# A change to a kernel

A Trainium2 kernel in raw Bass. Each change is traced through the code before it is run; then its result is given, and at the end why.

## The inputs

From the reference program:

~~~python
D_MODEL = 1024
BATCH = 1
SEQ = 1024
DEPTH = 1
MIX_WIDTH = D_MODEL // 2
HG_KEY_DIM = 128
HG_HEADS = MIX_WIDTH // HG_KEY_DIM
HG_VAL_DIM = MIX_WIDTH // HG_HEADS
HG_KEY_WIDTH = HG_HEADS * HG_KEY_DIM
HG_WIDTH = HG_HEADS * HG_VAL_DIM
HG_CHUNK = 64
DIFF_HEAD_DIM = 64
DIFF_HEADS = MIX_WIDTH // (2 * DIFF_HEAD_DIM)
DIFF_QK_WIDTH = DIFF_HEADS * 2 * DIFF_HEAD_DIM
DIFF_V_WIDTH = DIFF_HEADS * 2 * DIFF_HEAD_DIM
Q_BLOCK = 128
IN_WIDTH = 2 * HG_KEY_WIDTH + 2 * HG_WIDTH + 2 * DIFF_QK_WIDTH + 2 * DIFF_V_WIDTH + 2 * D_MODEL
RMS_EPS = 1e-6
kernel_name = "hybrid_hgrn2_diffattn_gated_block"
_drawn_inputs = setup_inputs
def setup_inputs(seed: int = 0) -> dict:
    key = jax.random.key(seed)
    ks = jax.random.split(key, 20)
    f32 = jnp.float32
    n = lambda k, shape, s: jax.random.normal(k, shape, f32) * s
    return {
        "x": n(ks[0], (BATCH, SEQ, D_MODEL), 1.0),
        "c": n(ks[1], (BATCH, D_MODEL), 1.0),
        "w_ada": n(ks[2], (DEPTH, D_MODEL, 3 * D_MODEL), D_MODEL ** -0.5),
        "b_ada": n(ks[3], (DEPTH, 3 * D_MODEL), 0.01),
        "g_pre": 1.0 + n(ks[4], (DEPTH, D_MODEL), 0.02),
        "g_post": 1.0 + n(ks[5], (DEPTH, D_MODEL), 0.02),
        "w_in": n(ks[6], (DEPTH, D_MODEL, IN_WIDTH), D_MODEL ** -0.5),
        "lb_logits": n(ks[7], (DEPTH + 1, HG_KEY_WIDTH), 0.5),
        "hg_norm_gain": 1.0 + n(ks[8], (DEPTH, HG_WIDTH), 0.02),
        "lambda_q1": n(ks[9], (DEPTH, DIFF_HEAD_DIM), 0.1),
        "lambda_k1": n(ks[10], (DEPTH, DIFF_HEAD_DIM), 0.1),
        "lambda_q2": n(ks[11], (DEPTH, DIFF_HEAD_DIM), 0.1),
        "lambda_k2": n(ks[12], (DEPTH, DIFF_HEAD_DIM), 0.1),
        "diff_norm_gain": 1.0 + n(ks[13], (DEPTH, DIFF_V_WIDTH), 0.02),
        "w_branch_a": n(ks[14], (DEPTH, HG_WIDTH, D_MODEL), HG_WIDTH ** -0.5),
        "w_branch_b": n(ks[15], (DEPTH, DIFF_V_WIDTH, D_MODEL), DIFF_V_WIDTH ** -0.5),
        "w_out": n(ks[16], (DEPTH, D_MODEL, D_MODEL), D_MODEL ** -0.5),
    }
def setup_inputs(seed=0):
    import zlib
    import numpy as np
    out = dict(_drawn_inputs(seed))
    spreads = {}
    factors = {'b_ada': 3.826,
     'g_pre': 3.243,
     'g_post': 13.595,
     'hg_norm_gain': 31.342,
     'lambda_q1': 27.691,
     'lambda_k1': 41.558,
     'lambda_k2': 37.352,
     'diff_norm_gain': 38.007,
     'lambda_q2': 8.0}
    for name, (base, spread) in spreads.items():
        noise = np.random.default_rng([zlib.crc32(name.encode()), seed]).standard_normal(out[name].shape)
        drawn = base * np.exp(spread * noise) if base else spread * noise
        out[name] = __import__('jax').numpy.asarray(drawn.astype(out[name].dtype))
    for name, factor in factors.items():
        out[name] = (out[name] * factor).astype(out[name].dtype)
    return out
~~~

## The kernel

This version passes the check below. Parts that the changes do not touch are left out, as marked.

~~~python
from contextlib import ExitStack
import numpy as np
import concourse.bass as bass
from concourse import mybir
ALU = mybir.AluOpType
ACT = mybir.ActivationFunctionType
AX_X = mybir.AxisListType.X
F32 = mybir.dt.float32
F32R = mybir.dt.float32r
I32 = mybir.dt.int32
P = 128
D = 1024
S = 1024
KT = D // P
NT = S // P
HALF = 512
HEADS = 4
MIX = 512
LEVELS = [1, 2, 4, 8, 16, 32, 64]
EPS = 1e-6
LAM_INIT = 0.8 - 0.6 * 1.0
NEG = -1e30
BIG = 2.0 ** 64
DOWN = 2.0 ** -8
UP = 2.0 ** 16
RS = 2.0 ** -12
OVER = P / (RS * 2.0 ** 128)
RS_HALF = 2.0 ** -6
HEAD_KINDS = ["f", "q", "i", "hg", "dq", "dk", "dv", "dg"]
BASE = {"q": 0, "f": 512, "i": 1024, "hg": 1536, "dq": 2048, "dk": 2560, "dv": 3072, "dg": 3584,
        "ma": 4096, "mb": 5120}
SLOTS = 2 * len(HEAD_KINDS)
ROUNDS = HEADS + 2
TILES = ROUNDS * SLOTS // 2
BY_DVE = {"hg", "dq", "dk", "dg"}
def kind_of(j):
    r, k = divmod(j, len(HEAD_KINDS))
    if r < HEADS:
        return HEAD_KINDS[k], BASE[HEAD_KINDS[k]] + P * r
    name = "ma" if r == HEADS else "mb"
    return name, BASE[name] + P * k
def dve_reads(g):
    return sum(kind_of(n // 2)[0] in BY_DVE for n in range(g))
def units(r, s, v):
    out = []
    a = r - 1
    att = 0 <= a < HEADS
    rec = r < HEADS
    if v == 0:
        if att and s < 2:
            out.append(("ssa", a, s))
        if att and 2 <= s <= 9:
            out.append(("pv", a, s - 2))
        if att and 1 <= s <= 8:
            out.append(("tr", a, 2 * (s - 1)))
        if att and s <= 7:
            out.append(("qk", a, s))
        if att and s in (10, 11):
            out.append(("ssb", a, s - 10))
        if rec:
            out += {10: [("vt", r, 0)], 11: [("vt", r, 1)], 12: [("lev", r, 8)], 13: [("kt", r, 1)],
                    14: [("dvt", r, 0), ("st", r, 1)], 15: [("o", r, 0)]}.get(s, [])
    else:
        if att and 5 <= s <= 8:
            out.append(("tr", a, 2 * (s - 1) + 1))
        if rec:
            out += {4: [("lev", r, 0)], 5: [("lev", r, 1)], 6: [("lev", r, 2)], 7: [("lev", r, 3)],
                    8: [("lev", r, 4)], 9: [("lev", r, 5)], 10: [("lev", r, 6)], 11: [("lev", r, 7)],
                    12: [("kt", r, 0)], 13: [("st", r, 0)], 14: [("dvt", r, 1)], 15: [("o", r, 1)]}.get(s, [])
        if r >= HEADS and (r, s) != (HEADS, 0):
            n = SLOTS * (r - HEADS) + s - 1
            out.append(("br", 0, n))
    return out
def all_units():
    out = [u for r in range(ROUNDS) for s in range(SLOTS) for v in range(2) for u in units(r, s, v)]
    return out + [("br", 0, 2 * SLOTS - 1)]
ORDER = all_units()
AT = {u: n for n, u in enumerate(ORDER)}
BANK_Y = {"ssa": "act", "pv": "act", "vt": "act", "kt": "act", "o": "act", "lev": "dve", "st": "dve", "br": "dve"}
BANK_X = {"tr": "act", "dvt": "act", "ssb": "act"}
def before(u, names):
    return sum(x[0] in names for x in ORDER[:AT[u]])
def y_act(u):
    return before(u, [k for k, e in BANK_Y.items() if e == "act"])
def y_dve(u):
    return before(u, [k for k, e in BANK_Y.items() if e == "dve"])
def x_act(u):
    return before(u, list(BANK_X))
def build(nc, x, c, w_ada, b_ada, g_pre, g_post, w_in, lb_logits, hg_norm_gain, lambda_q1, lambda_k1,
          lambda_q2, lambda_k2, diff_norm_gain, w_branch_a, w_branch_b, w_out, out):
    ctx = ExitStack()
    with ctx:
        BLOCK = 4096
        START = 16512
        def block_at(name, at, n=1, dt=F32, shape=None):
            return nc.alloc_sbuf_tensor_at(name, shape or [P, n * 1024], dt, offset=START + int(at * BLOCK))
        h_hi = block_at("h_hi", 0, 8, F32R)
        h_lo = block_at("h_lo", 8, 8, F32R)
        ada = block_at("ada", 0, 16)
        oa = block_at("oa", 16, 4)
        ob = block_at("ob", 20, 4)
# ... lines 102 to 107 left out
        kt = block_at("kt", 32)
# ... lines 109 to 111 left out
        gate_a = block_at("gate_a", 36)
        stage = block_at("stage", 37)
        gate_b = block_at("gate_b", 38)
        y = block_at("y", 30, 8)
        f2 = block_at("f2", 50, 1, F32, [P, HALF])
        q_st = [block_at(f"q_st{m}", 39 + m, 1, F32R) for m in range(2)]
        k_hh = [block_at(f"k_hh{m}", 41 + m, 1, F32R) for m in range(2)]
# ... lines 119 to 121 left out
        p1 = block_at("p1", 48)
        at = block_at("at", 49)
        x_in = block_at("x_in", 31, 8)
        x_t = block_at("x_t", 39, 8)
        acc = block_at("acc", 16, 2)
        h_tmp = [block_at(f"h_tmp{n}", 18 + n) for n in range(2)]
        sq_x = block_at("sq_x", 20)
        y_hi = [block_at(f"y_hi{m}", 39 + m, 1, F32R) for m in range(8)]
        y_lo = [block_at(f"y_lo{m}", 47 + m if m < 3 else (16 + m - 3 if m < 7 else 38), 1, F32R) for m in range(8)]
        wo_raw = block_at("wo_raw", 30, 8)
        wo_hi = block_at("wo_hi", 0, 8, F32R)
        wo_lo = block_at("wo_lo", 8, 8, F32R)
        small_at = [START + 50 * BLOCK + 2048]
        def small(name, n, dt=F32):
            t = nc.alloc_sbuf_tensor_at(name, [P, n], dt, offset=small_at[0])
            small_at[0] += 4 * ((n + 7) // 8 * 8)
            return t
# ... lines 139 to 143 left out
        def col(n):
            used[0] += n
            return cols[:, used[0] - n:used[0]]
# ... lines 147 to 149 left out
        mod_s, mod_b, mod_1 = col(KT), col(KT), col(KT)
        gain_a, gain_b = col(HEADS), col(HEADS)
# ... lines 152 to 155 left out
        mx, nm, den, rden, c1 = col(2), col(4), col(4), col(2), col(1)
        ss_o, r_o, t_o = col(NT), col(NT), col(1)
        assert used[0] <= 256
        wb_even = nc.alloc_sbuf_tensor_at("wb_even", [P, HALF], F32, offset=small_at[0])
        masks = [small(f"mask{n}", 64) for n in range(len(LEVELS))]
        wb_odd = [block_at("wb_odd_a", 37.5, 1, F32, [P, HALF]), block_at("wb_odd_b", 38, 1, F32, [P, HALF])]
        lam_in = block_at("lam_in", 47, 1, F32, [P, 4, 64])
        ada_g = block_at("ada_g", 39, 8)
        acc_g = block_at("acc_g", 47)
# ... lines 165 to 169 left out
        pj = [ctx.enter_context(nc.psum_tensor(f"pj{n}", [P, HALF], F32)) for n in range(2)]
        sp = ctx.enter_context(nc.psum_tensor("sp", [P, 2, 1024], F32))
        bx = ctx.enter_context(nc.psum_tensor("bx", [P, HALF], F32))
        by = ctx.enter_context(nc.psum_tensor("by", [P, HALF], F32))
        def sem(name):
            return ctx.enter_context(nc.semaphore(name))
# ... lines 176 to 192 left out
        s_htmp = sem("s_htmp")
        s_hhi = sem("s_hhi")
        s_h = sem("s_h")
# ... lines 196 to 202 left out
        s_proj = sem("s_proj")
        s_pa = sem("s_pa")
        s_pd = sem("s_pd")
        s_unit = {n: sem("s_u_" + n) for n in ("ssa", "pv", "tr", "ssb", "vt", "lev", "kt", "dvt", "st", "o", "br", "qk")}
        s_ya = sem("s_ya")
        s_yd = sem("s_yd")
# ... lines 209 to 217 left out
        s_rva, s_rvb = sem("s_rva"), sem("s_rvb")
        s_rta, s_rtb = sem("s_rta"), sem("s_rtb")
        s_oah = sem("s_oah")
        s_obh = sem("s_obh")
        s_wb = [sem(f"s_wb{n}") for n in range(2)]
        s_wo = [sem(f"s_wo{n}") for n in range(KT)]
        s_wohi = sem("s_wohi")
        s_wolo = sem("s_wolo")
        s_yhi = sem("s_yhi")
        s_ylo = sem("s_ylo")
# ... lines 228 to 246 left out
        nc_ok = nc.allow_non_contiguous_dma(reason="columns of small vectors")
        ctx.enter_context(nc_ok)
        block = ctx.enter_context(nc.Block())
        def wb_of(n):
            m = (n // 2) % 8
            return wb_even if m % 2 == 0 else wb_odd[n // 16]
        def tr_count(tiles):
            h, i = divmod(tiles, NT)
            return 12 * h + i + max(0, i - 4)
        @block.sync
        def _(sp_):
# ... lines 258 to 274 left out
            def load_w(j):
                _, base = kind_of(j)
                if j >= 2:
                    sp_.wait_ge(s_wlo, j - 1)
                sp_.dma_start(w_raw[j % 2][:, :].rearrange("p (k n) -> p k n", k=KT),
                              w_in_v[:, :, base:base + P]).then_inc(s_w[j % 2], 16)
            def load_wb(n):
                b, m = divmod(n // 2, 8)
                if n == 2:
                    sp_.wait_ge(s_oah, 2 * HEADS)
                if n >= 4:
                    sp_.wait_ge(s_unit["br"], n - 2)
                else:
                    sp_.wait_ge(s_upd, 8 * HEADS)
                if n == 18:
                    sp_.wait_ge(s_obh, 2 * HEADS)
                src = (w_branch_a if b == 0 else w_branch_b)[0].rearrange("(k p) n -> p k n", p=P)
                sp_.dma_start(wb_of(n)[:, :].rearrange("p (k n) -> p k n", k=4),
                              src[:, :, m * P:(m + 1) * P]).then_inc(s_wb[(n // 2) % 2], 16)
            for j in range(TILES):
                load_w(j)
                if j == 1:
                    sp_.wait_ge(s_h, KT)
                    for kt_ in range(KT):
                        sp_.dma_start(ada_g[:, kt_ * D:(kt_ + 1) * D],
                                      w_ada[0, kt_ * P:(kt_ + 1) * P, 2 * D:3 * D]).then_inc(s_agl, 16)
                r, kk = divmod(j, 8)
                if j >= HEADS * 8:
                    load_wb(2 * (j - HEADS * 8))
            for m in range(KT):
                sp_.wait_ge(s_ylo, m + 1)
                sp_.dma_start(wo_raw[:, m * D:(m + 1) * D], w_out[0, m * P:(m + 1) * P, :]).then_inc(s_wo[m], 16)
            for t in range(NT):
                if t == 0:
                    sp_.wait_ge(s_unit["br"], 32)
                if t >= 2:
                    sp_.wait_ge(s_fin, t - 1)
                sp_.dma_start(res[t % 2][:, :], x_v[t * P:(t + 1) * P, :]).then_inc(s_xr[t % 2], 16)
                if t >= 1:
                    sp_.wait_ge(s_fin, t)
# ... lines 315 to 321 left out
            def select(t, view, pattern, base, mult, fill, op=ALU.is_ge):
                pool.affine_select(out=view, in_=view, compare_op=op, fill=fill, base=base,
                                   pattern=pattern, channel_multiplier=mult).then_inc(s_const, 1)
                done[0] += 1
# ... lines 326 to 347 left out
        N_CONST = 10 + 2 + 7 + 7
        @block.tensor
        def _(pe):
            def unit_start(u):
                if u[0] in BANK_X:
                    if x_act(u):
                        pe.wait_ge(s_xa, x_act(u))
                elif u[0] in BANK_Y:
                    if y_act(u):
                        pe.wait_ge(s_ya, y_act(u))
                    if y_dve(u):
                        pe.wait_ge(s_yd, y_dve(u))
            def unit(u):
# ... lines 361 to 431 left out
                elif name == "br":
                    b, mh = divmod(n, SLOTS)
                    half = mh % 2
                    o = (oa, ob)[b]
                    pe.wait_ge((s_oah, s_obh)[b], 2 * HEADS - 1 + half)
                    pe.wait_ge(s_wb[(n // 2) % 2], 16 * (n // 4 + 1))
                    for h4 in range(HEADS):
                        last = pe.matmul(by[:, :], wb_of(n)[:, h4 * P:(h4 + 1) * P],
                                         o[:, h4 * S + half * HALF:h4 * S + (half + 1) * HALF],
                                         start=(h4 == 0), stop=(h4 == HEADS - 1))
                last.then_inc(s_unit[name], 1)
            pe.wait_ge(s_const, N_CONST)
            for n in range(2 * KT):
                kk, half = n % KT, n // KT
                pe.wait_ge(s_xn, 4 * (half + 1))
                if n >= 4:
                    pe.wait_ge(s_xt, n - 3)
# ... lines 449 to 457 left out
            for g in range(ROUNDS * SLOTS):
# ... lines 459 to 475 left out
                for kk in range(KT):
                    if kk == KT // 2:
                        for u in units(r, s, 1):
                            unit(u)
                    if g == 0:
                        pe.wait_ge(s_h, kk + 1)
                    wh, wl = (w[j % 2][:, kk * P:(kk + 1) * P] for w in (w_hi, w_lo))
                    hs = slice(kk * S + half * HALF, kk * S + (half + 1) * HALF)
                    pe.matmul(pj[g % 2][:, :], wh, h_hi[:, hs], start=(kk == 0), stop=False)
                    pe.matmul(pj[g % 2][:, :], wh, h_lo[:, hs], start=False, stop=False)
                    last = pe.matmul(pj[g % 2][:, :], wl, h_hi[:, hs], start=False, stop=(kk == KT - 1))
                last.then_inc(s_proj, 1)
            unit(("br", 0, 2 * SLOTS - 1))
            for n in range(KT):
# ... lines 490 to 511 left out
        def _(act):
# ... lines 513 to 531 left out
            for n in range(2 * KT):
                kk, half = n % KT, n // KT
                act.wait_ge(s_xtr, n + 1)
                act.activation(x_t[:, kk * S + half * HALF:kk * S + (half + 1) * HALF],
                               sp[:, (n % 4) // 2, (n % 2) * HALF:(n % 2 + 1) * HALF], ACT.Copy).then_inc(s_xt, 1)
            act.wait_ge(s_lamd, 1)
            act.activation(lam_exp, lam_sum, ACT.Exp).then_inc(s_lame, 1)
            for kk in range(KT):
                act.wait_ge(s_htmp, kk + 1)
                act.activation(h_hi[:, kk * S:(kk + 1) * S], h_tmp[kk % 2][:, :], ACT.Copy).then_inc(s_hhi, 1)
            def evict(g):
                name, _ = kind_of(g // 2)
                r, s = divmod(g, SLOTS)
                src = pj[g % 2]
                ts = slice((g % 2) * HALF, (g % 2 + 1) * HALF)
                act.wait_ge(s_proj, g + 1)
                if name == "f":
                    if r:
                        act.wait_ge(s_unit["st"], 2 * r)
                    act.activation(f[:, ts], src[:, :], ACT.Sigmoid)
                    act.activation(k[:, ts], src[:, :], ACT.Sigmoid, scale=-1.0).then_inc(s_pa, 1)
                elif name == "q":
                    if r:
                        act.wait_ge(s_unit["o"], 2 * r)
                    act.activation(q[:, ts], src[:, :], ACT.Copy).then_inc(s_pa, 1)
                elif name == "i":
                    if r:
                        act.wait_ge(s_oah, 2 * r)
                    act.activation(stage[:, ts], src[:, :], ACT.Copy).then_inc(s_pa, 1)
                elif name == "dv":
                    act.wait_ge(s_unit["vt"], 2 * (r + 1))
                    act.activation(stage[:, ts], src[:, :], ACT.Copy).then_inc(s_pa, 1)
                elif name in ("hg", "dg"):
                    if r:
                        act.wait_ge(s_oah if name == "hg" else s_obh, 2 * r)
                    act.activation((gate_a if name == "hg" else gate_b)[:, ts], src[:, :], ACT.Sigmoid).then_inc(s_pa, 1)
                elif name == "dq":
                    if r:
                        act.wait_ge(s_unit["qk"], 16 * r)
                    else:
                        act.wait_ge(s_agd, KT)
                    for m in range(2):
                        last = act.activation(q_st[m][0:64, ts], src[64 * m:64 * m + 64, :], ACT.Copy)
                    last.then_inc(s_pa, 1)
                elif name == "dk":
                    for m in range(2):
                        act.activation(k_hh[m][0:64, ts], src[64 * m:64 * m + 64, :], ACT.Copy)
                        last = act.activation(k_hh[m][64:P, ts], src[64 * m:64 * m + 64, :], ACT.Copy)
                    last.then_inc(s_pa, 1)
                else:
                    n = g - SLOTS * HEADS
                    if n:
                        act.wait_ge(s_ysum, n)
                    else:
                        act.wait_ge(s_upd, 8 * HEADS)
                    act.activation(sig[:, :], src[:, :], ACT.Sigmoid).then_inc(s_pa, 1)
            def unit(u):
                name, h, n = u
                if name == "qk":
                    i, w = n, (n + 1) * P
                    for m in range(2):
                        no = NT * h + i
                        act.wait_ge(s_max, 2 * no + m + 1)
                        if m == 0 and no >= 2:
                            act.wait_ge(s_unit["tr"], tr_count(no - 1))
                        if m == 1 and i > 0:
                            act.wait_ge(s_comb, no)
                        if m == 1 and i == 0 and h > 0:
                            act.wait_ge(s_obh, 2 * h)
                        dst = p0[i % 2] if m == 0 else p1
                        act.activation(dst[:, 0:w], sp[:, m, 0:w], ACT.Exp, bias=nm[:, 2 * (i % 2) + m:2 * (i % 2) + m + 1],
                                       scale=0.125, accum_out=den[:, 2 * (i % 2) + m:2 * (i % 2) + m + 1]).then_inc(s_exp, 1)
                elif name == "tr":
                    i, half = divmod(n, 2)
                    w = min(4, i + 1 - 4 * half) * P
                    act.wait_ge(s_unit["tr"], before(u, ["tr"]) + 1)
                    if half == 0 and NT * h + i > 0:
                        act.wait_ge(s_unit["pv"], NT * h + i)
                    act.activation(at[:, half * HALF:half * HALF + w], bx[:, 0:w], ACT.Copy).then_inc(s_xa, 1)
                elif name == "pv":
                    act.wait_ge(s_unit["pv"], NT * h + n + 1)
                    act.activation(ob[:, h * S + n * P:h * S + (n + 1) * P], by[:, 0:P], ACT.Copy).then_inc(s_ya, 1)
                elif name == "vt":
                    act.wait_ge(s_unit["vt"], 2 * h + n + 1)
                    act.activation(v_tok[:, n * HALF:(n + 1) * HALF], by[:, :], ACT.Copy).then_inc(s_ya, 1)
                elif name == "dvt":
                    act.wait_ge(s_unit["dvt"], 2 * h + n + 1)
                    act.activation(va_tok[:, n * HALF:(n + 1) * HALF], bx[:, :], ACT.Copy).then_inc(s_xa, 1)
                elif name == "kt":
                    act.wait_ge(s_unit["kt"], 2 * h + n + 1)
                    act.activation(kt[:, n * HALF:(n + 1) * HALF], by[:, :], ACT.Copy).then_inc(s_ya, 1)
                elif name == "o":
                    act.wait_ge(s_unit["o"], 2 * h + n + 1)
                    act.activation(oa[:, h * S + n * HALF:h * S + (n + 1) * HALF], by[:, :], ACT.Copy).then_inc(s_ya, 1)
                    if n == 1:
                        for z in range(2):
                            act.wait_ge(s_clipa, 2 * h + z + 1)
                            zs = slice(z * HALF, (z + 1) * HALF)
                            act.activation(stage[:, zs], stage[:, zs], ACT.Square, scale=DOWN).then_inc(s_sqa, 1)
                elif name == "ssa":
                    act.wait_ge(s_unit["ssa"], 2 * h + n + 1)
                    act.activation(stage[:, n * HALF:(n + 1) * HALF], by[:, :], ACT.Copy).then_inc(s_ya, 1)
                elif name == "ssb":
                    act.wait_ge(s_unit["ssb"], 2 * h + n + 1)
                    act.activation(p1[:, n * HALF:(n + 1) * HALF], bx[:, :], ACT.Copy).then_inc(s_xa, 1)
                elif name == "br" and n >= SLOTS and n % 2 == 1:
                    m = (n - SLOTS) // 2
                    act.wait_ge(s_ysum, n + 1)
                    if m == 0:
                        act.wait_ge(s_obh, 2 * HEADS)
                    act.activation(y_hi[m][:, :], y[:, m * S:(m + 1) * S], ACT.Copy).then_inc(s_yhi, 1)
            def root(rv, rt, buf, h, n):
                act.wait_ge(rv, 2 * h + n + 1)
                zs = slice(n * HALF, (n + 1) * HALF)
                act.activation(buf[:, zs], buf[:, zs], ACT.Sqrt).then_inc(rt, 1)
            for g in range(ROUNDS * SLOTS):
                r, s = divmod(g, SLOTS)
                if g:
                    evict(g - 1)
                for u in units(r, s, 0):
                    unit(u)
                if 1 <= r <= HEADS and s in (1, 2):
                    root(s_rva, s_rta, stage, r - 1, s - 1)
                if 1 <= r <= HEADS and s in (11, 12):
                    root(s_rvb, s_rtb, p1, r - 1, s - 11)
                for u in units(r, s, 1):
                    unit(u)
                if 1 <= r <= HEADS and s == 9:
                    for z in range(2):
                        act.wait_ge(s_clipb, 2 * (r - 1) + z + 1)
                        zs = slice(z * HALF, (z + 1) * HALF)
                        act.activation(p1[:, zs], p1[:, zs], ACT.Square, scale=DOWN).then_inc(s_sqb, 1)
            evict(ROUNDS * SLOTS - 1)
            unit(("br", 0, 2 * SLOTS - 1))
            for kk in range(KT):
                act.wait_ge(s_wo[kk], 16)
                act.activation(wo_hi[:, kk * D:(kk + 1) * D], wo_raw[:, kk * D:(kk + 1) * D], ACT.Copy).then_inc(s_wohi, 1)
            act.wait_ge(s_gb, 1)
            act.activation(gp_row[:, 0:HALF], bx[:, :], ACT.Copy)
            act.activation(gp_row[:, HALF:D], by[:, :], ACT.Copy).then_inc(s_gpr, 1)
            for t in range(NT):
                act.wait_ge(s_y2, t + 1)
# ... lines 674 to 679 left out
        def _(dve):
            seq = [0]
            def then(ins):
                seq[0] += 1
                ins.then_inc(s_dv, 1)
                dve.wait_ge(s_dv, seq[0])
# ... lines 686 to 713 left out
            then(dve.tensor_scalar(mod_1, mod_1, 1.0, None, ALU.add))
            then(dve.tensor_tensor(mod_s, mod_1, pre_col, ALU.mult))
            dve.wait_ge(s_xt, 2 * KT)
            def h_low(kk):
                dve.wait_ge(s_hhi, kk + 1)
                ks = slice(kk * S, (kk + 1) * S)
                dve.tensor_tensor(h_lo[:, ks], h_tmp[kk % 2][:, :], h_hi[:, ks].bitcast(F32), ALU.subtract).then_inc(s_h, 1)
            for kk in range(KT):
                if kk >= 2:
                    dve.wait_ge(s_h, kk - 1)
                dve.tensor_scalar(h_tmp[kk % 2][:, :], x_t[:, kk * S:(kk + 1) * S], mod_s[:, kk:kk + 1],
                                  mod_b[:, kk:kk + 1], ALU.mult, ALU.add).then_inc(s_htmp, 1)
                if kk:
                    h_low(kk - 1)
            h_low(KT - 1)
            dve.wait_ge(s_lame, 1)
            then(dve.tensor_tensor(neg_lam, lam_exp[:, 1:2], lam_exp[:, 0:1], ALU.subtract))
            then(dve.tensor_scalar(neg_lam, neg_lam, -LAM_INIT, None, ALU.add))
# ... lines 732 to 734 left out
            def evict(g):
                name, _ = kind_of(g // 2)
                r, s = divmod(g, SLOTS)
                src = pj[g % 2]
                ts = slice((g % 2) * HALF, (g % 2 + 1) * HALF)
                if name == "f":
                    dve.wait_ge(s_pa, g + 1)
                    dve.tensor_scalar(f[:, ts], f[:, ts], one_less_lb[:, r:r + 1], lb[:, r:r + 1], ALU.mult, ALU.add)
                    dve.tensor_scalar(k[:, ts], k[:, ts], one_less_lb[:, r:r + 1], None, ALU.mult).then_inc(s_f, 1)
                elif name in ("hg", "dg"):
                    dve.wait_ge(s_pa, g + 1)
                    gate = gate_a if name == "hg" else gate_b
                    dve.tensor_tensor(gate[:, ts], gate[:, ts], src[:, :], ALU.mult).then_inc(s_pd, 1)
                elif name == "dq":
                    dve.wait_ge(s_pa, g + 1)
                    for m in range(2):
                        last = dve.tensor_tensor(q_st[m][64:P, ts], src[64 * m:64 * m + 64, :],
                                                 q_st[m][0:64, ts].bitcast(F32), ALU.subtract)
                    last.then_inc(s_pd, 1)
                elif name == "dk":
                    dve.wait_ge(s_pa, g + 1)
                    for m in range(2):
                        for half in range(2):
                            hp = slice(64 * half, 64 * half + 64)
                            last = dve.tensor_tensor(k_ll[m][hp, ts], src[64 * m:64 * m + 64, :],
                                                     k_hh[m][0:64, ts].bitcast(F32), ALU.subtract)
                    last.then_inc(s_pd, 1)
            def update(h, g):
                fs = {1: f[:, :], 2: f2[:, :], 4: f[:, 0:256], 8: f[:, 256:384], 16: f[:, 384:448], 32: f[:, 448:480],
                      64: f64_, 128: f128_}
                pairs = fs[g].rearrange("p (b s) -> p b s", s=2)
                dve.tensor_tensor(fs[2 * g], pairs[:, :, 0], pairs[:, :, 1], ALU.mult)
                qv = q[:, :].rearrange("p (b s j) -> p b s j", s=2, j=g)[:, :, 1, :]
                kv = k[:, :].rearrange("p (b s j) -> p b s j", s=2, j=g)[:, :, 0, :]
                shape = [P, 512 // g, g]
                dve.tensor_tensor(qv, qv, pairs[:, :, 0:1].to_broadcast(shape), ALU.mult)
                dve.tensor_tensor(kv, kv, pairs[:, :, 1:2].to_broadcast(shape), ALU.mult).then_inc(s_upd, 1)
            def unit(u):
# ... lines 773 to 821 left out
                elif name in ("ssa", "ssb"):
# ... lines 823 to 830 left out
                    dve.scalar_tensor_tensor(out=buf[:, zs], in0=buf[:, zs], scalar=OVER, in1=buf[:, zs], op0=ALU.is_gt,
                                             op1=ALU.mult).then_inc(s_rva if name == "ssa" else s_rvb, 1)
                elif name == "br":
                    m, half = divmod(n % SLOTS, 2)
                    dve.wait_ge(s_unit["br"], n + 1)
                    dve.wait_ge(s_pa, SLOTS * HEADS + n + 1)
                    ys = y[:, m * S + half * HALF:m * S + (half + 1) * HALF]
                    if n < SLOTS:
                        dve.tensor_tensor(ys, by[:, :], sig[:, :], ALU.mult).then_inc(s_yd, 1)
                        dve.wait_ge(s_yd, y_dve(u) + 1)
                        dve.tensor_copy(t_o, sig[:, 0:1]).then_inc(s_ysum, 1)
                    else:
                        dve.tensor_tensor(sig[:, :], by[:, :], sig[:, :], ALU.mult).then_inc(s_yd, 1)
                        dve.wait_ge(s_yd, y_dve(u) + 1)
                        dve.tensor_tensor(ys, ys, sig[:, :], ALU.add).then_inc(s_ysum, 1)
            def y_low(m):
                dve.wait_ge(s_yhi, m + 1)
                dve.tensor_tensor(y_lo[m][:, :], y[:, m * S:(m + 1) * S], y_hi[m][:, :].bitcast(F32),
                                  ALU.subtract).then_inc(s_ylo, 1)
            def combine(h, i):
                w, pair = (i + 1) * P, 2 * (i % 2)
                dve.wait_ge(s_exp, 2 * (NT * h + i) + 2)
                then(dve.reciprocal(rden[:, 0:2], den[:, pair:pair + 2]))
                then(dve.tensor_tensor(c1, rden[:, 1:2], neg_lam, ALU.mult))
                then(dve.tensor_scalar(p1[:, 0:w], p1[:, 0:w], c1, None, ALU.mult))
                dve.scalar_tensor_tensor(out=p0[i % 2][:, 0:w], in0=p0[i % 2][:, 0:w], scalar=rden[:, 0:1], in1=p1[:, 0:w],
                                         op0=ALU.mult, op1=ALU.add).then_inc(s_comb, 1)
            def finish(rt, o, gain, gate, h, n, done):
                dve.wait_ge(rt, 2 * h + n + 1)
                buf = stage if o is oa else p1
                zs = slice(n * HALF, (n + 1) * HALF)
                os_ = o[:, h * S + n * HALF:h * S + (n + 1) * HALF]
                then(dve.tensor_tensor(os_, os_, buf[:, zs], ALU.mult))
                dve.scalar_tensor_tensor(out=os_, in0=os_, scalar=gain[:, h:h + 1], in1=gate[:, zs],
                                         op0=ALU.mult, op1=ALU.mult).then_inc(done, 1)
            for g in range(ROUNDS * SLOTS):
                r, s = divmod(g, SLOTS)
                a = r - 1
                if g:
                    evict(g - 1)
                for u in units(r, s, 0):
                    unit(u)
                if r == 0 and s == 4:
                    dve.wait_ge(s_agl, 16 * KT)
                    for kk in range(KT):
# ... lines 876 to 883 left out
                    dve.wait_ge(s_gps, 1)
                    then(dve.tensor_tensor(gate_col, bx[:, 0:KT], b_gate, ALU.add))
                    dve.tensor_tensor(gate_col, gate_col, post_col, ALU.mult).then_inc(s_gp, 1)
                if 1 <= r <= HEADS and s in (1, 2):
                    finish(s_rta, oa, gain_a, gate_a, a, s - 1, s_oah)
                if 1 <= r <= HEADS and s in (11, 12):
                    finish(s_rtb, ob, gain_b, gate_b, a, s - 11, s_obh)
                if r == HEADS + 1 and s >= 3 and s % 2 == 1:
                    y_low((s - 3) // 2)
                for u in units(r, s, 1):
                    unit(u)
                if 1 <= r <= HEADS and s <= 7:
                    combine(a, s)
                if 1 <= r <= HEADS and s == 9:
                    dve.wait_ge(s_ya, y_act(("pv", a, 7)) + 1)
                    for z in range(2):
                        dve.tensor_scalar(p1[:, z * HALF:(z + 1) * HALF], ob[:, a * S + z * HALF:a * S + (z + 1) * HALF],
# ... lines 901 to 903 left out
            for kk in range(KT):
                dve.wait_ge(s_wohi, kk + 1)
                ks = slice(kk * D, (kk + 1) * D)
                dve.tensor_tensor(wo_lo[:, ks], wo_raw[:, ks], wo_hi[:, ks].bitcast(F32), ALU.subtract).then_inc(s_wolo, 1)
            for t in range(NT):
                dve.wait_ge(s_y2s, t + 1)
                then(dve.tensor_scalar(ss_o[:, t:t + 1], ss_o[:, t:t + 1], RS / D, EPS * RS, ALU.mult, ALU.add))
# ... lines 911 to 922 left out
_INS = ["x", "c", "w_ada", "b_ada", "g_pre", "g_post", "w_in", "lb_logits", "hg_norm_gain", "lambda_q1", "lambda_k1",
        "lambda_q2", "lambda_k2", "diff_norm_gain", "w_branch_a", "w_branch_b", "w_out"]
def kernel(**inputs):
# ... lines 926 to 929 left out
    for name in _INS:
        a = np.ascontiguousarray(inputs[name])
        arrays[f"in_{name}"] = a
        args.append(nc.dram_tensor(f"in_{name}", a.shape, mybir.dt.from_np(a.dtype), kind="ExternalInput").ap())
    out = nc.dram_tensor("out_x", inputs["x"].shape, F32, kind="ExternalOutput").ap()
# ... lines 935 to 938 left out
~~~

## The check

Each version is built for the chip and then run in the instruction-level simulator with its race detector on. The run must end, and the outputs must be finite and agree with the reference within bounds. A version can fail by a data race, a semaphore race, a deadlock, NaN or inf, wrong values, a read of memory that it has not written, or a refusal by the build. The simulator fills memory that was never written with NaN and refuses most reads of bytes that still belong to an earlier tile.

## Change 1, to the kernel above

~~~diff
--- before.py
+++ after.py
@@ -55,21 +55,20 @@
             out.append(("tr", a, 2 * (s - 1)))
         if att and s <= 7:
             out.append(("qk", a, s))
-        if att and s in (10, 11):
-            out.append(("ssb", a, s - 10))
         if rec:
-            out += {10: [("vt", r, 0)], 11: [("vt", r, 1)], 12: [("lev", r, 8)], 13: [("kt", r, 1)],
+            out += {10: [("lev", r, 6)], 11: [("lev", r, 8)], 12: [("vt", r, 1)], 13: [("kt", r, 1)],
                     14: [("dvt", r, 0), ("st", r, 1)], 15: [("o", r, 0)]}.get(s, [])
+        if att and s in (11, 12):
+            out.append(("ssb", a, s - 11))
     else:
         if att and 5 <= s <= 8:
             out.append(("tr", a, 2 * (s - 1) + 1))
         if rec:
             out += {4: [("lev", r, 0)], 5: [("lev", r, 1)], 6: [("lev", r, 2)], 7: [("lev", r, 3)],
-                    8: [("lev", r, 4)], 9: [("lev", r, 5)], 10: [("lev", r, 6)], 11: [("lev", r, 7)],
+                    8: [("lev", r, 4)], 9: [("lev", r, 5)], 10: [("lev", r, 7)], 11: [("vt", r, 0)],
                     12: [("kt", r, 0)], 13: [("st", r, 0)], 14: [("dvt", r, 1)], 15: [("o", r, 1)]}.get(s, [])
         if r >= HEADS and (r, s) != (HEADS, 0):
-            n = SLOTS * (r - HEADS) + s - 1
-            out.append(("br", 0, n))
+            out.append(("br", 0, SLOTS * (r - HEADS) + s - 1))
     return out
 def all_units():
     out = [u for r in range(ROUNDS) for s in range(SLOTS) for v in range(2) for u in units(r, s, v)]
@@ -78,6 +77,9 @@
 AT = {u: n for n, u in enumerate(ORDER)}
 BANK_Y = {"ssa": "act", "pv": "act", "vt": "act", "kt": "act", "o": "act", "lev": "dve", "st": "dve", "br": "dve"}
 BANK_X = {"tr": "act", "dvt": "act", "ssb": "act"}
+ROOTS_A = {(r, s + (r < HEADS)): s - 1 for r in range(1, HEADS + 1) for s in (1, 2)}
+O_SPLITS = {(HEADS, 0): [(0, 0), (0, 1), (0, 2)], (HEADS, 1): [(0, 3)], (HEADS, 2): [(0, 4)],
+            (HEADS, 10): [(1, 0), (1, 1), (1, 2)], (HEADS, 12): [(1, 3)], (HEADS, 13): [(1, 4)]}
 def before(u, names):
     return sum(x[0] in names for x in ORDER[:AT[u]])
 def y_act(u):
@@ -112,7 +114,14 @@
         gate_a = block_at("gate_a", 36)
         stage = block_at("stage", 37)
         gate_b = block_at("gate_b", 38)
-        y = block_at("y", 30, 8)
+        Y_AT = [34, 36, 37, 39, 40, 41, 42, 43]
+        y = [block_at(f"y{m}", Y_AT[m]) for m in range(KT)]
+        y_lo = [block_at(f"y_lo{m}", Y_AT[m], 1, F32R) for m in range(KT)]
+        y_hi = [block_at(f"y_hi{m}", (16 if m < 4 else 26) + m, 1, F32R) for m in range(KT)]
+        o_lo = [block_at(f"o{b}_lo", 16 + 4 * n, 4, F32R) for n, b in enumerate("ab")]
+        o_hi = [block_at(f"o{b}_hi", 30 + 14 * n, 4, F32R) for n, b in enumerate("ab")]
+        wb_hi = block_at("wb_hi", 35, 1, F32R, [P, HALF])
+        wb_lo = block_at("wb_lo", 35.5, 1, F32R, [P, HALF])
         f2 = block_at("f2", 50, 1, F32, [P, HALF])
         q_st = [block_at(f"q_st{m}", 39 + m, 1, F32R) for m in range(2)]
         k_hh = [block_at(f"k_hh{m}", 41 + m, 1, F32R) for m in range(2)]
@@ -126,9 +135,8 @@
         acc = block_at("acc", 16, 2)
         h_tmp = [block_at(f"h_tmp{n}", 18 + n) for n in range(2)]
         sq_x = block_at("sq_x", 20)
-        y_hi = [block_at(f"y_hi{m}", 39 + m, 1, F32R) for m in range(8)]
-        y_lo = [block_at(f"y_lo{m}", 47 + m if m < 3 else (16 + m - 3 if m < 7 else 38), 1, F32R) for m in range(8)]
-        wo_raw = block_at("wo_raw", 30, 8)
+        WO_AT = [38, 47, 48, 49, 26, 27, 28, 29]
+        wo_raw = [block_at(f"wo_raw{m}", WO_AT[m]) for m in range(KT)]
         wo_hi = block_at("wo_hi", 0, 8, F32R)
         wo_lo = block_at("wo_lo", 8, 8, F32R)
         small_at = [START + 50 * BLOCK + 2048]
@@ -156,9 +164,8 @@
         mx, nm, den, rden, c1 = col(2), col(4), col(4), col(2), col(1)
         ss_o, r_o, t_o = col(NT), col(NT), col(1)
         assert used[0] <= 256
-        wb_even = nc.alloc_sbuf_tensor_at("wb_even", [P, HALF], F32, offset=small_at[0])
+        wb_raw = nc.alloc_sbuf_tensor_at("wb_raw", [P, HALF], F32, offset=small_at[0])
         masks = [small(f"mask{n}", 64) for n in range(len(LEVELS))]
-        wb_odd = [block_at("wb_odd_a", 37.5, 1, F32, [P, HALF]), block_at("wb_odd_b", 38, 1, F32, [P, HALF])]
         lam_in = block_at("lam_in", 47, 1, F32, [P, 4, 64])
         ada_g = block_at("ada_g", 39, 8)
         acc_g = block_at("acc_g", 47)
@@ -219,7 +226,11 @@
         s_rta, s_rtb = sem("s_rta"), sem("s_rtb")
         s_oah = sem("s_oah")
         s_obh = sem("s_obh")
-        s_wb = [sem(f"s_wb{n}") for n in range(2)]
+        s_wb = sem("s_wb")
+        s_wbhi = sem("s_wbhi")
+        s_wblo = sem("s_wblo")
+        s_ohi = [sem(f"s_ohi{b}") for b in "ab"]
+        s_olo = [sem(f"s_olo{b}") for b in "ab"]
         s_wo = [sem(f"s_wo{n}") for n in range(KT)]
         s_wohi = sem("s_wohi")
         s_wolo = sem("s_wolo")
@@ -247,9 +258,6 @@
         nc_ok = nc.allow_non_contiguous_dma(reason="columns of small vectors")
         ctx.enter_context(nc_ok)
         block = ctx.enter_context(nc.Block())
-        def wb_of(n):
-            m = (n // 2) % 8
-            return wb_even if m % 2 == 0 else wb_odd[n // 16]
         def tr_count(tiles):
             h, i = divmod(tiles, NT)
             return 12 * h + i + max(0, i - 4)
@@ -278,32 +286,32 @@
                     sp_.wait_ge(s_wlo, j - 1)
                 sp_.dma_start(w_raw[j % 2][:, :].rearrange("p (k n) -> p k n", k=KT),
                               w_in_v[:, :, base:base + P]).then_inc(s_w[j % 2], 16)
-            def load_wb(n):
-                b, m = divmod(n // 2, 8)
-                if n == 2:
-                    sp_.wait_ge(s_oah, 2 * HEADS)
-                if n >= 4:
-                    sp_.wait_ge(s_unit["br"], n - 2)
+            def load_wb(m):
+                b, mm = divmod(m, KT)
+                if m:
+                    sp_.wait_ge(s_wblo, m)
                 else:
                     sp_.wait_ge(s_upd, 8 * HEADS)
-                if n == 18:
-                    sp_.wait_ge(s_obh, 2 * HEADS)
+                    sp_.wait_ge(s_yd, 9 * HEADS)
                 src = (w_branch_a if b == 0 else w_branch_b)[0].rearrange("(k p) n -> p k n", p=P)
-                sp_.dma_start(wb_of(n)[:, :].rearrange("p (k n) -> p k n", k=4),
-                              src[:, :, m * P:(m + 1) * P]).then_inc(s_wb[(n // 2) % 2], 16)
+                sp_.dma_start(wb_raw[:, :].rearrange("p (k n) -> p k n", k=HEADS),
+                              src[:, :, mm * P:(mm + 1) * P]).then_inc(s_wb, 16)
             for j in range(TILES):
                 load_w(j)
                 if j == 1:
-                    sp_.wait_ge(s_h, KT)
+                    sp_.wait_ge(s_h, 2 * KT)
                     for kt_ in range(KT):
                         sp_.dma_start(ada_g[:, kt_ * D:(kt_ + 1) * D],
                                       w_ada[0, kt_ * P:(kt_ + 1) * P, 2 * D:3 * D]).then_inc(s_agl, 16)
                 r, kk = divmod(j, 8)
                 if j >= HEADS * 8:
-                    load_wb(2 * (j - HEADS * 8))
+                    load_wb(j - HEADS * 8)
             for m in range(KT):
-                sp_.wait_ge(s_ylo, m + 1)
-                sp_.dma_start(wo_raw[:, m * D:(m + 1) * D], w_out[0, m * P:(m + 1) * P, :]).then_inc(s_wo[m], 16)
+                if m == 0:
+                    sp_.wait_ge(s_obh, 2 * HEADS)
+                if m == 4:
+                    sp_.wait_ge(s_proj, ROUNDS * SLOTS)
+                sp_.dma_start(wo_raw[m][:, :], w_out[0, m * P:(m + 1) * P, :]).then_inc(s_wo[m], 16)
             for t in range(NT):
                 if t == 0:
                     sp_.wait_ge(s_unit["br"], 32)
@@ -432,13 +440,14 @@
                 elif name == "br":
                     b, mh = divmod(n, SLOTS)
                     half = mh % 2
-                    o = (oa, ob)[b]
-                    pe.wait_ge((s_oah, s_obh)[b], 2 * HEADS - 1 + half)
-                    pe.wait_ge(s_wb[(n // 2) % 2], 16 * (n // 4 + 1))
+                    pe.wait_ge(s_olo[b], 4 + half)
+                    pe.wait_ge(s_wblo, n // 2 + 1)
                     for h4 in range(HEADS):
-                        last = pe.matmul(by[:, :], wb_of(n)[:, h4 * P:(h4 + 1) * P],
-                                         o[:, h4 * S + half * HALF:h4 * S + (half + 1) * HALF],
-                                         start=(h4 == 0), stop=(h4 == HEADS - 1))
+                        wh, wl = (w[:, h4 * P:(h4 + 1) * P] for w in (wb_hi, wb_lo))
+                        os_ = slice(h4 * S + half * HALF, h4 * S + (half + 1) * HALF)
+                        pe.matmul(by[:, :], wh, o_hi[b][:, os_], start=(h4 == 0), stop=False)
+                        pe.matmul(by[:, :], wh, o_lo[b][:, os_], start=False, stop=False)
+                        last = pe.matmul(by[:, :], wl, o_hi[b][:, os_], start=False, stop=(h4 == HEADS - 1))
                 last.then_inc(s_unit[name], 1)
             pe.wait_ge(s_const, N_CONST)
             for n in range(2 * KT):
@@ -477,8 +486,8 @@
                     if kk == KT // 2:
                         for u in units(r, s, 1):
                             unit(u)
-                    if g == 0:
-                        pe.wait_ge(s_h, kk + 1)
+                    if g < 2:
+                        pe.wait_ge(s_h, g * KT + kk + 1)
                     wh, wl = (w[j % 2][:, kk * P:(kk + 1) * P] for w in (w_hi, w_lo))
                     hs = slice(kk * S + half * HALF, kk * S + (half + 1) * HALF)
                     pe.matmul(pj[g % 2][:, :], wh, h_hi[:, hs], start=(kk == 0), stop=False)
@@ -536,9 +545,11 @@
                                sp[:, (n % 4) // 2, (n % 2) * HALF:(n % 2 + 1) * HALF], ACT.Copy).then_inc(s_xt, 1)
             act.wait_ge(s_lamd, 1)
             act.activation(lam_exp, lam_sum, ACT.Exp).then_inc(s_lame, 1)
-            for kk in range(KT):
-                act.wait_ge(s_htmp, kk + 1)
-                act.activation(h_hi[:, kk * S:(kk + 1) * S], h_tmp[kk % 2][:, :], ACT.Copy).then_inc(s_hhi, 1)
+            for n in range(2 * KT):
+                half, kk = divmod(n, KT)
+                act.wait_ge(s_htmp, n + 1)
+                act.activation(h_hi[:, kk * S + half * HALF:kk * S + (half + 1) * HALF], h_tmp[n % 2][:, 0:HALF],
+                               ACT.Copy).then_inc(s_hhi, 1)
             def evict(g):
                 name, _ = kind_of(g // 2)
                 r, s = divmod(g, SLOTS)
@@ -637,23 +648,35 @@
                 elif name == "br" and n >= SLOTS and n % 2 == 1:
                     m = (n - SLOTS) // 2
                     act.wait_ge(s_ysum, n + 1)
-                    if m == 0:
-                        act.wait_ge(s_obh, 2 * HEADS)
-                    act.activation(y_hi[m][:, :], y[:, m * S:(m + 1) * S], ACT.Copy).then_inc(s_yhi, 1)
+                    act.activation(y_hi[m][:, :], y[m][:, :], ACT.Copy).then_inc(s_yhi, 1)
             def root(rv, rt, buf, h, n):
                 act.wait_ge(rv, 2 * h + n + 1)
                 zs = slice(n * HALF, (n + 1) * HALF)
                 act.activation(buf[:, zs], buf[:, zs], ACT.Sqrt).then_inc(rt, 1)
+            def wb_high(m):
+                act.wait_ge(s_wb, 16 * (m + 1))
+                if m:
+                    act.wait_ge(s_unit["br"], 2 * m)
+                act.activation(wb_hi[:, :], wb_raw[:, :], ACT.Copy).then_inc(s_wbhi, 1)
+            def o_high(b, n):
+                done = (s_oah, s_obh)[b]
+                cut = slice(n * S, (n + 1) * S) if n < 3 else slice(3 * S + (n - 3) * HALF, 3 * S + (n - 2) * HALF)
+                act.wait_ge(done, 2 * (n + 1) if n < 3 else 4 + n)
+                act.activation(o_hi[b][:, cut], (oa, ob)[b][:, cut], ACT.Copy).then_inc(s_ohi[b], 1)
             for g in range(ROUNDS * SLOTS):
                 r, s = divmod(g, SLOTS)
                 if g:
                     evict(g - 1)
                 for u in units(r, s, 0):
                     unit(u)
-                if 1 <= r <= HEADS and s in (1, 2):
-                    root(s_rva, s_rta, stage, r - 1, s - 1)
-                if 1 <= r <= HEADS and s in (11, 12):
-                    root(s_rvb, s_rtb, p1, r - 1, s - 11)
+                if (r, s) in ROOTS_A:
+                    root(s_rva, s_rta, stage, r - 1, ROOTS_A[r, s])
+                if 1 <= r <= HEADS and s in (12, 13):
+                    root(s_rvb, s_rtb, p1, r - 1, s - 12)
+                for b, n in O_SPLITS.get((r, s), []):
+                    o_high(b, n)
+                if r >= HEADS and s % 2 == 1:
+                    wb_high(KT * (r - HEADS) + s // 2)
                 for u in units(r, s, 1):
                     unit(u)
                 if 1 <= r <= HEADS and s == 9:
@@ -665,7 +688,7 @@
             unit(("br", 0, 2 * SLOTS - 1))
             for kk in range(KT):
                 act.wait_ge(s_wo[kk], 16)
-                act.activation(wo_hi[:, kk * D:(kk + 1) * D], wo_raw[:, kk * D:(kk + 1) * D], ACT.Copy).then_inc(s_wohi, 1)
+                act.activation(wo_hi[:, kk * D:(kk + 1) * D], wo_raw[kk][:, :], ACT.Copy).then_inc(s_wohi, 1)
             act.wait_ge(s_gb, 1)
             act.activation(gp_row[:, 0:HALF], bx[:, :], ACT.Copy)
             act.activation(gp_row[:, HALF:D], by[:, :], ACT.Copy).then_inc(s_gpr, 1)
@@ -714,18 +737,22 @@
             then(dve.tensor_scalar(mod_1, mod_1, 1.0, None, ALU.add))
             then(dve.tensor_tensor(mod_s, mod_1, pre_col, ALU.mult))
             dve.wait_ge(s_xt, 2 * KT)
-            def h_low(kk):
-                dve.wait_ge(s_hhi, kk + 1)
-                ks = slice(kk * S, (kk + 1) * S)
-                dve.tensor_tensor(h_lo[:, ks], h_tmp[kk % 2][:, :], h_hi[:, ks].bitcast(F32), ALU.subtract).then_inc(s_h, 1)
-            for kk in range(KT):
-                if kk >= 2:
-                    dve.wait_ge(s_h, kk - 1)
-                dve.tensor_scalar(h_tmp[kk % 2][:, :], x_t[:, kk * S:(kk + 1) * S], mod_s[:, kk:kk + 1],
+            def h_part(n):
+                half, kk = divmod(n, KT)
+                return kk, slice(kk * S + half * HALF, kk * S + (half + 1) * HALF)
+            def h_low(n):
+                dve.wait_ge(s_hhi, n + 1)
+                _, ks = h_part(n)
+                dve.tensor_tensor(h_lo[:, ks], h_tmp[n % 2][:, 0:HALF], h_hi[:, ks].bitcast(F32), ALU.subtract).then_inc(s_h, 1)
+            for n in range(2 * KT):
+                kk, ks = h_part(n)
+                if n >= 2:
+                    dve.wait_ge(s_h, n - 1)
+                dve.tensor_scalar(h_tmp[n % 2][:, 0:HALF], x_t[:, ks], mod_s[:, kk:kk + 1],
                                   mod_b[:, kk:kk + 1], ALU.mult, ALU.add).then_inc(s_htmp, 1)
-                if kk:
-                    h_low(kk - 1)
-            h_low(KT - 1)
+                if n:
+                    h_low(n - 1)
+            h_low(2 * KT - 1)
             dve.wait_ge(s_lame, 1)
             then(dve.tensor_tensor(neg_lam, lam_exp[:, 1:2], lam_exp[:, 0:1], ALU.subtract))
             then(dve.tensor_scalar(neg_lam, neg_lam, -LAM_INIT, None, ALU.add))
@@ -834,7 +861,7 @@
                     m, half = divmod(n % SLOTS, 2)
                     dve.wait_ge(s_unit["br"], n + 1)
                     dve.wait_ge(s_pa, SLOTS * HEADS + n + 1)
-                    ys = y[:, m * S + half * HALF:m * S + (half + 1) * HALF]
+                    ys = y[m][:, half * HALF:(half + 1) * HALF]
                     if n < SLOTS:
                         dve.tensor_tensor(ys, by[:, :], sig[:, :], ALU.mult).then_inc(s_yd, 1)
                         dve.wait_ge(s_yd, y_dve(u) + 1)
@@ -845,8 +872,16 @@
                         dve.tensor_tensor(ys, ys, sig[:, :], ALU.add).then_inc(s_ysum, 1)
             def y_low(m):
                 dve.wait_ge(s_yhi, m + 1)
-                dve.tensor_tensor(y_lo[m][:, :], y[:, m * S:(m + 1) * S], y_hi[m][:, :].bitcast(F32),
+                dve.tensor_tensor(y_lo[m][:, :], y[m][:, :], y_hi[m][:, :].bitcast(F32),
                                   ALU.subtract).then_inc(s_ylo, 1)
+            def wb_low(m):
+                dve.wait_ge(s_wbhi, m + 1)
+                dve.tensor_tensor(wb_lo[:, :], wb_raw[:, :], wb_hi[:, :].bitcast(F32), ALU.subtract).then_inc(s_wblo, 1)
+            def o_low(b, n):
+                cut = slice(n * S, (n + 1) * S) if n < 3 else slice(3 * S + (n - 3) * HALF, 3 * S + (n - 2) * HALF)
+                dve.wait_ge(s_ohi[b], n + 1)
+                dve.tensor_tensor(o_lo[b][:, cut], (oa, ob)[b][:, cut], o_hi[b][:, cut].bitcast(F32),
+                                  ALU.subtract).then_inc(s_olo[b], 1)
             def combine(h, i):
                 w, pair = (i + 1) * P, 2 * (i % 2)
                 dve.wait_ge(s_exp, 2 * (NT * h + i) + 2)
@@ -868,8 +903,10 @@
                 a = r - 1
                 if g:
                     evict(g - 1)
+                late = [u for u in units(r, s, 0) if u[0] == "ssa" and r < HEADS]
                 for u in units(r, s, 0):
-                    unit(u)
+                    if u not in late:
+                        unit(u)
                 if r == 0 and s == 4:
                     dve.wait_ge(s_agl, 16 * KT)
                     for kk in range(KT):
@@ -884,16 +921,22 @@
                     dve.wait_ge(s_gps, 1)
                     then(dve.tensor_tensor(gate_col, bx[:, 0:KT], b_gate, ALU.add))
                     dve.tensor_tensor(gate_col, gate_col, post_col, ALU.mult).then_inc(s_gp, 1)
-                if 1 <= r <= HEADS and s in (1, 2):
-                    finish(s_rta, oa, gain_a, gate_a, a, s - 1, s_oah)
-                if 1 <= r <= HEADS and s in (11, 12):
-                    finish(s_rtb, ob, gain_b, gate_b, a, s - 11, s_obh)
+                if (r, s) in ROOTS_A:
+                    finish(s_rta, oa, gain_a, gate_a, a, ROOTS_A[r, s], s_oah)
+                if 1 <= r <= HEADS and s in (12, 13):
+                    finish(s_rtb, ob, gain_b, gate_b, a, s - 12, s_obh)
+                for b, n in O_SPLITS.get((r, s), []):
+                    o_low(b, n)
+                if r >= HEADS and s % 2 == 1:
+                    wb_low(KT * (r - HEADS) + s // 2)
                 if r == HEADS + 1 and s >= 3 and s % 2 == 1:
                     y_low((s - 3) // 2)
                 for u in units(r, s, 1):
                     unit(u)
                 if 1 <= r <= HEADS and s <= 7:
                     combine(a, s)
+                for u in late:
+                    unit(u)
                 if 1 <= r <= HEADS and s == 9:
                     dve.wait_ge(s_ya, y_act(("pv", a, 7)) + 1)
                     for z in range(2):
@@ -904,7 +947,7 @@
             for kk in range(KT):
                 dve.wait_ge(s_wohi, kk + 1)
                 ks = slice(kk * D, (kk + 1) * D)
-                dve.tensor_tensor(wo_lo[:, ks], wo_raw[:, ks], wo_hi[:, ks].bitcast(F32), ALU.subtract).then_inc(s_wolo, 1)
+                dve.tensor_tensor(wo_lo[:, ks], wo_raw[kk][:, :], wo_hi[:, ks].bitcast(F32), ALU.subtract).then_inc(s_wolo, 1)
             for t in range(NT):
                 dve.wait_ge(s_y2s, t + 1)
                 then(dve.tensor_scalar(ss_o[:, t:t + 1], ss_o[:, t:t + 1], RS / D, EPS * RS, ALU.mult, ALU.add))
~~~

### Trace

1. The diff, in order.
- `units`: "ssb" moves to s 11, 12 and after the rec units; "lev" 6, 7, 8 and "vt" shift (banks by, bx).
- `ROOTS_A`, `O_SPLITS`: new schedules.
- SBUF map: `y[m]` at `Y_AT`, `y_lo` on the same blocks, `y_hi` at 16..19 and 30..33, `oa_lo` 16, `ob_lo` 20, `oa_hi` 30..33, `ob_hi` 44..47, `wb_hi`/`wb_lo` 35, `wo_raw` at `WO_AT`, `wb_raw` on the masks.
- Semaphores: `s_wb` single, new `s_wbhi`, `s_wblo`, `s_ohi`, `s_olo`.
- SP: `load_wb`, `s_h` 2*KT, `wo_raw` waits.
- PE: "br" with three matmuls per h4, `s_h` per half.
- ACT: h halves, `wb_high`, `o_high`, root slots.
- DVE: h halves, `wb_low`, `o_low`, `late`, finish slots.

2. Order of "vt" within a round. ORDER at s=10: v0 lev6, v1 lev7; s=11: v0 lev8, ssb0, v1 vt0; s=12: v0 vt1, ssb1, v1 kt0; s=13: kt1, st0. `act.wait_ge(s_unit["vt"], 2 * h + n + 1)` needs vt0 before vt1: met. Lev order 0 to 8 is ascending, where the old order put 8 after 7 as well. "i" is evicted at g=4,5, "dv" at g=12,13. `evict("dv")` at g=12 is run by ACT at iteration s=13 and waits `s_unit["vt"]` 2(r+1); vt1 is issued on PE at s=12 v0. Closed.

3. Does lev 8 need data that is not ready at s=11? The update calls lie in an omitted part of the DVE unit. Levels' updates run in the order of lev units; lev 7 comes at s=10 v1 and lev 8 at s=11 v0, order preserved. `load_wb(0)` waits `s_upd` 32, so eight updates per head, and `s_yd` 9*HEADS = 36.

4. Is 36 the right level of `s_yd`? DVE bank-Y units are lev (9 per head) and st (2 per head), so 11 per head. After four heads 44. The wait guards `wb_raw` over the masks, read by lev. The 36th increment arrives in head 3: three heads give 33, then lev0..lev2 of head 3 make 36. That alone is too weak, but `s_upd` 32 joins it. What remains to check is a mask read by lev 8 of head 3. Lev 8, and which lev reads masks, are in omitted lines. `load_w(32)` precedes `load_wb(0)` on SP and waits `s_wlo` 31. Do the increments count as assumed, though: does st increment `s_yd`? `BANK_Y` lists it as "dve", and `y_dve` counts it, so PE needs it. If `s_upd` 32 is issued in the unit after its mask reads, the level is closed; `update` for g=64 produces f128_, and the last update can be called in the unit of lev 8 before or after its mask product. Level n uses q,k after update(s) of g<level, so mask n is read before update of 2^n changes q and k.

5. Continuing: `LEVELS` has 7 entries, masks 0..6, `update` keys run 1..64 plus possibly more; 8 updates per head implies one further increment. Masks belong to levels 0..6 or so. The old kernel waited only on `s_upd` 32 for the same region (`wb_even` at the same offset), so the new wait adds to the old. The order among lev units is unchanged. The region's size is HALF x 4 = 2048 bytes per partition in both, no growth.

6. ssb on bank X. ORDER: ssb0 at s=11 v0, ssb1 s=12 v0, dvt0 s=14. PE waits `s_xa` by count. ACT runs the units in the same order with `before`. DVE's ssb handler waits in omitted lines; root at s=12, 13 follows DVE ssb at 11, 12. Root 0 at ACT iteration 12 needs `s_rvb` from DVE unit ssb0 at iteration 11. ACT unit ssb1 at iteration 12 v0 precedes it. Closed. `s_sqb` is given at s=9, before. p1 in the next round: ACT qk i=0 m=1 waits `s_obh` 2*h, and finish at s=13 of the former round gives it.

7. Root A for r<HEADS: `ROOTS_A` keys (r,2):0, (r,3):1; r=4: (4,1):0, (4,2):1. DVE `late` ssa: at r<4, s=0 runs after combine(a,0), s=1 after combine(a,1). ACT root(0) at iteration 2 waits `s_rva` from DVE iteration 0. Stage must be free for evict "i" of round r, g=4,5, at ACT iterations 5,6 with `s_oah` 2r: finish at DVE iterations 2,3. Met. gate_a: "hg" is g=6,7 later. In iteration 0, ACT does unit qk(a,0) before its own units of s=1; combine(a,0) waits `s_exp`, which ACT issues after unit ssa copy. PE: ssa1 at s=1 needs `y_act`: ACT's ssa0 copy. No DVE bank dependency, so late causes no cycle. DVE `s_max` for qk is served in v0 ahead of late. For r=4, not late: DVE s=0 runs ssa0 then qk0: order as before.

8. O_SPLITS at (4,0), n=0,1,2 for b=0: waits `s_oah` 2,4,6, met in round 3. `o_hi[0]` at blocks 30..33; who else uses them in round 4? kt sits at 32, and lines 102-107 and 109-111 hide 24..35. Old `y` at 30..37 was first written at round 4 s=1 by br 0, so 30..37 were free then apart from stage 37 and gate_a 36, since br 0 waited `s_oah` 8. kt was last read by st of head 3. ACT writes `o_hi` at iteration (4,0), where is the wait on st and o of head 3? ACT unit o(3,1) ran at iteration (3,15) v1 after `s_unit["o"]` 8, and PE orders st before o. The other hidden tensors (q,k,f,v_tok candidates) are read by PE units up to o(3,1), or by DVE updates, which precede st. Closed on PE completion for PE readers.

9. `oa_lo` at 16..19 overlays `oa` itself, in place: DVE reads `(oa)[:, cut]` and writes the same addresses elementwise, legal. ACT reads `oa` for `o_hi`, ordered by `s_ohi`. n=0 at (4,0) touches head 0 only: are earlier heads read again? No. Cut 3, 4 at (4,1),(4,2): `done` 4+n = 7, 8. ROOTS_A and finish precede in the same iterations. ACT at (4,1): root 0, o_high(0,3) waits `s_oah` 7 from DVE finish(…,0) at (4,1) after ACT's root 0. DVE then o_low waits `s_ohi`. Fine.

10. br 0 at PE (4,1) v1 waits `s_olo[0]` 4, `s_wblo` 1. `wb_high(0)` at ACT (4,1), wb_low(0) at DVE (4,1). The PE in iteration g=65 v0: ssa1, qk1. ACT evict(64) at iteration 65 needs projection 64: fine. br 1 at (4,2) waits `s_olo` 5: o_high(0,4) at (4,2) before unit v1. `s_wblo` 1 holds. br n is at s=n+1; m's high at s=2m+1, waiting `s_unit["br"]` 2m; br 2m-1 was issued at s=2m. Closed. For m=8: round 5 s=1 is g=81, br at (5,1) is n=16; br 15 at (5,0). Good. The last, m=15, s=15, br 30. Good, br 31 tail.

11. `wb_hi` at 35, written at (4,1): hidden tenant of 35, but old `y` also covered 35 (m=5) only at br 10. The tenant may be attention's v or at-token tensor used in round 4. Yet `y[0]` now at 34 is written by br 0. `va_tok` must stay live through pv of round 4 (s up to 9); old y block 34 (m=4) was written at br 8, s=9 to 10; block 35 at s≥11. Old y m=0..3 at 30..33 were written s=1..8. If 34 or 35 held `va_tok`, the new writes collide. Its candidates are also 24..29 and 43..47; k_ll takes 43,44, p0 pair 45/46 or similar, p1 48, at 49. `ob_hi` at 44..47 starts at (4,10), after the qk. The tenants are left out; f, k, q, v_tok, va_tok are among the plausible names and the deciding lines are not printed.

12. `y` blocks 36 and 37 are written by br 2 and 4: gate_a free after `s_oah` 8, stage too. Block 39, `y[3]`, at br 6 (s=7): q_st0 at 39 is read by qk of round 4 up to s=7! PE qk(3,7) is issued at (4,7) v0, before br 6 v1 on PE; DVE writes y[3] after `s_unit["br"]` 7, and PE matmuls complete in program order. Closed. `y[4]` at 40 br 8, 41..43 later: closed likewise.

13. `ob_hi` 44..47 at ACT (4,10), n=0..2, waits `s_obh` only 2,4,6. Block 44 (k_ll1) was read by qk, finished since ACT waited `s_max`. p0 lies near 45..47, read by PE tr (to s=8, ACT's tr wait) and by DVE combine at s=7; ACT's tr copy of tile 7 follows PE's tr, which follows combine. Closed. `ob_lo` in place at 20: cuts 3,4 at (4,12),(4,13) wait `s_obh` 7, 8 from finish there; PE br 16 waits `s_olo[1]` 4. The read of ob by p1 squares concerns head 3 only.

14. `y_hi` 16..19 overlays `oa_lo` and is written from br 17 on, past all reads by br 0..15; 30..33 (m 4..7) overlays `oa_hi`, likewise. `y_lo` is in place over `y[m]` after `s_yhi`. `wo_raw` 38 (gate_b), 48, 49, 47 from `s_obh` 8: block 47 is `ob_hi` head 3! `WO_AT[1]` = 47, and `o_hi` b=1 is at 30+14=44, four blocks, 44..47. SP waits `s_obh` 8 at m=0 only, but that loop comes after `load_wb(15)`, which waits `s_wblo` 15. At `s_wblo` 15, br up to 27 are complete (`wb_high(14)` waited 28); br 28..31 still read `ob_hi` block 47 for h4=3. The DMA into 47 is ordered only after `s_wblo` 15 and `s_obh`. Is block size full? `block_at("ob_hi", 44, 4)`: bytes 44..48 exclusive, so block 47 is included; `wo_raw1` at 47 is one block.

15. Test for a closing line: `load_w` waits `s_wlo` j-1, at most 46; m=0 waits `s_obh`; m=1 none. Nothing waits on `s_unit["br"]` 32 before `wo_raw[1]`. PE's br 28..31 read `o_hi[1][:, 3*S...]` after this. The DMA write and these matmul reads are unordered; possibly the values break too.

16. Forecast: the surest fault is the race on block 47 between the `wo_raw[1]` DMA and the matmuls of br 28 to 31, on every schedule unordered. The hidden tenants of 34 and 35 are a lesser doubt, also of the race kind.

Verdict before the run: it fails with a data race (chance of passing: 6 in 100).

### Result

The version failed with a data race.

~~~text
RaceCondition: Single-core race (core 0)
WRITE(wo_raw1_119) without proper synchronization with prior op READ(ob_hi_97) which is PE instruction #3616, but this WRITE is only synchronized with PE instructions through #3592. The current op is SDMA packets on HWDGE queue of SP (qSPDynamicHW) engines 0,1,2,3,4,5,6,7,8,9,10,11,12,13,14,15 (#97 on engine 0).
Prior Instruction I-5222 :  PE Matmult out=[dt.float32@by_set:[[512, 128], [1, 512]]] in=[dt.float32r@ob_hi_97_set+3072:[[4096, 128], [1, 512]], dt.float32r@wb_lo_99_set+384:[[512, 128], [1, 128]]] start_tensor_calc=False stop_tensor_calc=True tile_size=(128, 128) tile_position=(0, 0)  update:S[s_u_br]++1
Current Instruction I-314 :  SP DMACopy out=[dt.float32@wo_raw1_119_set:[[1024, 128], [1, 1024]]] in=[dt.float32@in_w_out_set+131072:[[1024, 128], [1, 1024]]] queue=qSPDynamicHW mode=Copy oob_is_err=True cce_op=AluOpType.bypass single_packet=False ant_dge_precooked=True  update:S[s_wo1]+=16
~~~

## Trying a fix

Steps 14 and 15 found it: `wo_raw1` overwrites block 47, head 3 of `ob_hi`. PE #3616, offset 3072 with `s_u_br`, is an even br's closing matmul; SP reaches only #3592. Waiting for all 32 br units at `m == 1` supplies the missing order; `wo_raw[0]` lies elsewhere.

~~~diff
--- before.py
+++ after.py
@@ -310,4 +310,6 @@
                 if m == 0:
                     sp_.wait_ge(s_obh, 2 * HEADS)
+                if m == 1:
+                    sp_.wait_ge(s_unit["br"], 2 * SLOTS)
                 if m == 4:
                     sp_.wait_ge(s_proj, ROUNDS * SLOTS)
~~~

Each br unit adds one to `s_unit["br"]` on its last matmul, so 32 follows every read of `ob_hi`, br 31 included. No cycle arises: br units need no `w_out` block, and ACT reads `wo_raw` only after its br loop. The count is already awaited at `t == 0`. The remaining risk is a left-out tile of the output stage lying under the new `y_hi`, `y_lo` or `wo_raw` blocks, which the first message would have hidden. Chance of passing: 80 in 100.

The patched version passed the check.

The run confirms that the missing order on block 47 was the only fault that the check met; the patched version was not run on a chip. The wait cures it but adds more order than needed: the loads of `wo_raw[2]` to `wo_raw[7]` also wait for br 31, though none lies on block 47. Loads 4 to 7 already waited for the last projection, which PE ends after br 30, so for them the patch adds only br 31. Giving block 47 to m=7, with the br wait there and the `s_proj` wait moved to the first m on blocks 26 to 29, would leave that load alone among the `w_out` loads waiting for br 31.

## Why change 1 failed

The deciding rule comes from the code and the message: a wait covers only the work that its count follows, and no semaphore linked this write to the last reads of the block. `s_obh` 8 covers the writes of `ob`, from which `ob_hi` is copied, and `s_wblo` 15 covers the split of weight tile 14, which br 28 and 29 read only after it. The Trainium skill (Trainium Architecture — The Big Picture) says engines run in parallel and synchronize only through semaphores, so a chip could multiply by `w_out` bytes; not run.

Before the change the br matmuls read `oa` and `ob` at blocks 16 to 23, while `wo_raw` lay at 30 to 37.

The trace in hindsight. The forecast was right. Step 14 decided it, by reading block 47 as head 3 of `ob_hi` and bounding the finished br units at br 27; step 15 found no wait for m=1.

Step 8 is false on two points. The old br 0 waited `s_oah` 7, from `2 * HEADS - 1 + half` with half 0, and not 8. It also led to a write of block 30 alone, since blocks 31 to 37 of the old `y` were written by later br units, as step 11 itself says in part; so the old code does not show that 30..37 were free at (4,1). Neither point touches block 47.

Two smaller slips leave their conclusions standing. Step 7 sees no DVE bank dependency for ssa1, although `unit_start` makes a bank-Y unit wait for `s_yd` too; the counted lev and st units belong to earlier rounds, so `late` still causes no cycle. Step 10 leaves tr 0 out of the PE's v0 units at (4,1).

Steps 3 to 6, 8, 11 and 13 rested partly on left-out lines; the placement of `k_ll` and p0 in steps 11 and 13 was a guess. The patched version keeps `y`, `wb_hi` and the `s_yd` 36 wait unchanged, so the doubts about blocks 34 and 35 and about the masks did not show in the simulator; that pass settles nothing about the chip.

To carry over. When a DMA prefetch buffer is placed over a live matmul operand, list the last matmul that reads each block and check that the DMA's issue is ordered after that matmul, by a wait on its count or through a chain of other waits. A wait that covers only the operand's producer, or the preparation of the weights, does not cover its last readers.
